# A change to a kernel

A Trainium2 kernel in raw Bass. Each change is traced through the code before it is run; then its result is given, and at the end why.

## The inputs

From the reference program:

~~~python
D_MODEL = 1024
BATCH = 1
SEQ = 1024
DEPTH = 2
N_META = 16
CONV_WIDTH = 4
NORM_EPS = 1e-6
RG_WIDTH = 2 * D_MODEL
RG_BLOCK = 256
RG_BLOCKS = RG_WIDTH // RG_BLOCK
RG_C = 8.0
DN_HEAD_DIM = 128
DN_QK_HEADS = D_MODEL // DN_HEAD_DIM
DN_V_HEADS = 2 * DN_QK_HEADS
DN_QK_WIDTH = DN_QK_HEADS * DN_HEAD_DIM
DN_V_WIDTH = DN_V_HEADS * DN_HEAD_DIM
DN_CONV_CH = 2 * DN_QK_WIDTH + DN_V_WIDTH
DN_PROJ = DN_CONV_CH + DN_V_WIDTH + 4 * DN_V_HEADS
CHUNK = 64
N_A_LAYERS = (DEPTH + 1) // 2
N_B_LAYERS = DEPTH // 2
kernel_name = "hybrid_rglru_gdn_meta_encoder"
_drawn_inputs = setup_inputs
def setup_inputs(seed: int = 0) -> dict:
    key = jax.random.key(seed)
    ks = jax.random.split(key, 16)
    nrm = jax.random.normal
    f32 = jnp.float32
    a0 = jax.random.uniform(ks[8], (N_A_LAYERS, 2, RG_WIDTH), f32, 0.9, 0.999)
    dt = jax.random.uniform(ks[13], (N_B_LAYERS, 2, DN_V_HEADS), f32, 0.001, 0.1)
    return {
        "x": nrm(ks[0], (BATCH, SEQ, D_MODEL), f32),
        "meta_tokens": nrm(ks[1], (N_META, D_MODEL), f32),
        "norm_w": 1.0 + 0.1 * nrm(ks[2], (DEPTH, 2, D_MODEL), f32),
        "rg_w_in": nrm(ks[3], (N_A_LAYERS, D_MODEL, 2 * RG_WIDTH), f32) * D_MODEL ** -0.5,
        "rg_conv_w": nrm(ks[4], (N_A_LAYERS, CONV_WIDTH, RG_WIDTH), f32) * CONV_WIDTH ** -0.5,
        "rg_conv_b": 0.01 * nrm(ks[5], (N_A_LAYERS, RG_WIDTH), f32),
        "rg_gate_w": nrm(ks[6], (N_A_LAYERS, 2, 2, RG_BLOCKS, RG_BLOCK, RG_BLOCK), f32) * RG_BLOCK ** -0.5,
        "rg_gate_b": 0.1 * nrm(ks[7], (N_A_LAYERS, 2, 2, RG_BLOCKS, RG_BLOCK), f32),
        "rg_lambda": jnp.log(a0) - jnp.log1p(-a0),
        "rg_w_out": nrm(ks[9], (N_A_LAYERS, RG_WIDTH, D_MODEL), f32) * RG_WIDTH ** -0.5,
        "dn_w_in": nrm(ks[10], (N_B_LAYERS, D_MODEL, DN_PROJ), f32) * D_MODEL ** -0.5,
        "dn_conv_w": nrm(ks[11], (N_B_LAYERS, CONV_WIDTH, DN_CONV_CH), f32) * CONV_WIDTH ** -0.5,
        "dn_a_log": jnp.log(jax.random.uniform(ks[12], (N_B_LAYERS, 2, DN_V_HEADS), f32, 1.0, 16.0)),
        "dn_dt_bias": jnp.log(jnp.expm1(dt)),
        "dn_norm_w": 1.0 + 0.1 * nrm(ks[14], (N_B_LAYERS, DN_HEAD_DIM), f32),
        "dn_w_out": nrm(ks[15], (N_B_LAYERS, DN_V_WIDTH, D_MODEL), f32) * DN_V_WIDTH ** -0.5,
    }
def setup_inputs(seed=0):
    import zlib
    import numpy as np
    out = dict(_drawn_inputs(seed))
    spreads = {}
    factors = {}
    for name, (base, spread) in spreads.items():
        noise = np.random.default_rng([zlib.crc32(name.encode()), seed]).standard_normal(out[name].shape)
        drawn = base * np.exp(spread * noise) if base else spread * noise
        out[name] = __import__('jax').numpy.asarray(drawn.astype(out[name].dtype))
    for name, factor in factors.items():
        out[name] = (out[name] * factor).astype(out[name].dtype)
    return out
~~~

## The kernel

This version passes the check below. Parts that the changes do not touch are left out, as marked.

~~~python
import math
from contextlib import ExitStack
import numpy as np
import concourse.bass as bass
from concourse import mybir
F32 = mybir.dt.float32
F32R = mybir.dt.float32r
ALU = mybir.AluOpType
ACT = mybir.ActivationFunctionType
P = 128
D = 1024
KT = D // P
SEQ, META = 1024, 16
T = SEQ + META
CH = 104
NC = T // CH
# ... lines 17 to 19 left out
CPB = 4
# ... lines 21 to 24 left out
V_HEADS = 16
EPS = 1e-6
LEVELS = 7
# ... lines 28 to 30 left out
B_NORM, B_CONVB, B_LAM, B_DNNORM = 0, 32, 48, 80
class Phase(ExitStack):
# ... lines 33 to 36 left out
    def semaphore(self, name):
        self.sems.append(self.enter_context(self.nc.semaphore(name)))
        return self.sems[-1]
    @property
    def passed(self):
        if not self._passed:
            self._passed.append(self.semaphore("passed"))
        return self._passed[0]
    def counter(self, name, per=0, start=1, ahead=0, given=0):
        self.counters.append(Sem(self.semaphore(name), per, start, ahead, given))
        return self.counters[-1]
    def block(self):
        if self.counters:
            with self.nc.Block() as block:
                def begin(e, which):
                    for k in self.counters[which::5]:
                        e.sem_inc(k.sem, k.start + k.given)
                block.gpsimd(lambda e: begin(e, 0))
                block.vector(lambda e: begin(e, 1))
                block.scalar(lambda e: begin(e, 2))
                block.tensor(lambda e: begin(e, 3))
                block.sync(lambda e: begin(e, 4))
        return self.programs.enter_context(self.nc.Block())
    def __exit__(self, *exc):
        self.programs.__exit__(*exc)
        if exc[0] is None:
            with self.nc.Block() as block:
                @block.gpsimd
                def _(e):
                    numbers = sorted(sem.num for sem in self.sems)
                    while numbers:
                        k = 1
                        while k < len(numbers) and numbers[k] == numbers[0] + k:
                            k += 1
                        e.sem_clear(range(numbers[0], numbers[0] + k))
                        numbers = numbers[k:]
        return super().__exit__(*exc)
class Sem:
    def __init__(self, sem, per=0, start=1, ahead=0, given=0):
        self.sem, self.per, self.start, self.ahead, self.given = sem, per, start, ahead, given
    def at(self, n, k):
        return n * self.per + (self.start + self.ahead + k)
def build(nc, x, meta_tokens, norm_w, rg_w_in, rg_conv_w, rg_conv_b, rg_gate_w, rg_gate_b, rg_lambda,
          rg_w_out, dn_w_in, dn_conv_w, dn_a_log, dn_dt_bias, dn_norm_w, dn_w_out, out):
    with ExitStack() as top:
        def sb(stack, name, shape, dt=F32, **side):
            return stack.enter_context(nc.sbuf_tensor(name, shape, dt, **side))
        def twin(stack, name, shape):
            at = (nc.sbuf_base + 31) // 32 * 32
# ... lines 86 to 91 stand in the diff
        qk_dram = nc.dram_tensor("qk_scratch", (2 * QK_HEADS, P, T), F32, kind="Internal").ap()
        z_dram = nc.dram_tensor("z_scratch", (V_HEADS, P, T), F32, kind="Internal").ap()
        krow_dram = nc.dram_tensor("krow_scratch", (QK_HEADS, CH, NC * P), F32, kind="Internal").ap()
        vrow_dram = nc.dram_tensor("vrow_scratch", (QK_HEADS, CH, NC * 2 * P), F32, kind="Internal").ap()
        ps = top.enter_context(nc.psum_tensor("ps", [P, 8, 512], F32))
        c = {
            "ident": sb(top, "ident", [P, P]),
            "ones": sb(top, "ones", [P, P]),
            "upto": sb(top, "upto", [CH, 2, CH]),
            "after": sb(top, "after", [CH, 2, CH]),
            "gram_mask": sb(top, "gram_mask", [CH, 2, 2, CH]),
            "level_mask": sb(top, "level_mask", [CH, LEVELS, 2, P], mybir.dt.bfloat16),
            "par": sb(top, "par", [P, 3, P]),
# ... lines 105 to 108 left out
            "eps": sb(top, "eps", [P, 1]),
# ... lines 110 to 113 left out
        y, ysum = (sb(s3, "rgo_y", [P, KT, T], side="right")[:, :, :], sb(s3, "rgo_ysum", [P, T], side="right")[:, :])
        with ExitStack() as s:
            yhi, ylo = tiles(sb(s, "rg_yhi", [P, KT, T], F32R)), twin(s, "rg_ylo", [P, KT, T])
            o_raw, ylo = (tiles(v) for v in ylo)
# ... lines 118 to 130 left out
        out_y, out_ysum, out_sq = (placed("out_" + name, shape, base + 4 * T * at)
                        for name, shape, at in (("y", [P, KT, T], 0), ("ysum", [P, T], KT), ("asq", [P, T], KT + 1)))
        with ExitStack() as s2:
            tables = sb(s2, "tables", [P, 5, 2 * NC * 16])
            t = {name: tables[0:P if name == "gt" else CH, i, :].rearrange("p (d k h) -> p d k h", d=2, k=NC)
                 for i, name in enumerate(("gc", "beta", "eg", "tail", "gt"))}
# ... lines 137 to 139 left out
            with ExitStack() as s:
                room = weight_room(sb, s, "dn")
                yhi, ylo = (tiles(sb(s, name, [P, KT, T], F32R)) for name in ("dn_yhi", "dn_ylo"))
                cols = dn_w_in[0].rearrange("(k p) m -> p k m", p=P)
                with s3:
                    with ExitStack() as s4:
                        ab = {"raw": sb(s4, "ab_raw", [P, KT, 4 * V_HEADS]),
# ... lines 147 to 153 stand in the diff
            dn_chunks(nc, sb, ps, c, t, qk_dram, krow_dram, vrow_dram, z_dram, nq_dram, rows_dram, o_dram, dn_w_out,
# ... lines 155 to 161 stand in the diff
        prow = sb(s, "prow", [P, 3, P])
        ROWS = 7
        hrow = sb(s, "hrow", [CH, ROWS, D])
        junk, ssq, diag = sb(s, "row_sq", [CH, 2, D]), sb(s, "row_ssq", [CH, NC]), sb(s, "row_diag", [CH, 2, CH])
        tmp, work = sb(s, "sp_tmp", [P, 4, 32]), sb(s, "sp_work", [P, 4, 32])
        sem = lambda n: s.semaphore(n)
        par_in, masks, par_t, par_done = sem("par_in"), sem("masks"), sem("par_t"), sem("par_done")
        row_in = [sem(f"row_in{i}") for i in range(ROWS)]
# ... lines 170 to 173 left out
        block = s.block()
        @block.sync
        def _(e):
# ... lines 177 to 186 left out
            for dst, src in loads:
                e.dma_start(dst, src).then_inc(par_in, 16)
            for k in range(NC):
                if k >= ROWS:
                    e.wait_ge(row_t, k - ROWS + 1)
                    e.wait_ge(row_sq, k - ROWS + 1)
# ... lines 193 to 196 left out
                if k == 0:
                    e.dma_start(hrow[0:META, 0, :], meta_tokens).then_inc(row_in[0], 16)
                    e.dma_start(hrow[META:CH, 0, :], x[0, 0:CH - META, :]).then_inc(row_in[0], 16)
                else:
                    e.dma_start(hrow[:, k % ROWS, :], x[0, k * CH - META:(k + 1) * CH - META, :]) \
                        .then_inc(row_in[k % ROWS], 16)
        @block.gpsimd
        def _(e):
# ... lines 205 to 240 left out
        def _(e):
            e.wait_ge(ident_ready, 1)
            e.wait_ge(par_in, 16 * 7)
            for k, rows in enumerate((P, 81, P)):
                ins = e.transpose(ps[:, 6, k * P:k * P + rows], prow[0:rows, k, :],
                                  c["ident"][0:rows, 0:rows])
            ins.then_inc(par_t, 1)
            def row_sums(k):
                e.wait_ge(diag_done, k + 1)
                e.matmul(ps[:, 4 + k // CPB, (k % CPB) * CH:(k % CPB + 1) * CH], c["ones"][0:CH, :], diag[:, k % 2, :],
                         start=True, stop=True).then_inc(row_sum, 1)
            for k in range(NC):
                slot = k % 2
                e.wait_ge(row_in[k % ROWS], 16 * (k // ROWS + 1 + (k % ROWS == 0)))
                if k >= 2:
                    e.wait_ge(row_free, k - 1)
                for b in range(KT):
                    o = ps[:, 2 * slot + b // 4, (b % 4) * CH:(b % 4 + 1) * CH]
                    ins = e.transpose(o, hrow[:, k % ROWS, b * P:(b + 1) * P], c["ident"][0:CH, 0:CH])
                ins.then_inc(row_t, 1)
                if k == 0:
                    e.wait_ge(masks, 2)
                    e.wait_ge(par_done, 3)
                else:
                    row_sums(k - 1)
            row_sums(NC - 1)
        @block.vector
        def _(e):
            for k in range(NC):
                if k == 1:
                    e.wait_ge(act_done, 3)
                    n = softplus(e, work, tmp[:, 1, :], tmp[:, 2, :], lambda i: work[:, i, :], dve_done)
                    e.tensor_scalar(c["rg_half_c"][:, :], work[:, 3, :], -4.0, None, ALU.mult)
                    e.tensor_scalar(c["rg_neg_half_c"][:, :], work[:, 3, :], 4.0, None, ALU.mult) \
                        .then_inc(dve_done, 1)
                    e.wait_ge(dve_done, n + 1)
                e.wait_ge(row_t, k + 1)
                src = ps[:, 2 * (k % 2):2 * (k % 2) + 2, 0:4 * CH].rearrange("p a (b t) -> p a b t", t=CH)
                dst = ht[:, :, k * CH:(k + 1) * CH].rearrange("p (a b) t -> p a b t", b=4)
                e.tensor_copy(dst, src).then_inc(row_free, 1)
                e.wait_ge(row_sq, k + 1)
                if k >= 2:
                    e.wait_ge(row_sum, k - 1)
                e.tensor_scalar(diag[:, k % 2, :], c["ident"][0:CH, 0:CH], ssq[:, k:k + 1], None, ALU.mult) \
                    .then_inc(diag_done, 1)
        @block.scalar
        def _(e):
            n = [0]
            def then(ins):
                n[0] += 1
                ins.then_inc(par_done, 1)
                e.wait_ge(par_done, n[0])
            e.wait_ge(par_t, 1)
            e.wait_ge(masks, 6)
            par = c["par"]
            then(e.activation(par[:, 0, :], ps[:, 6, 0:P], ACT.Copy))
            then(e.activation(par[:, 1, 0:81], ps[:, 6, P:P + 81], ACT.Copy))
            then(e.activation(par[:, 2, :], ps[:, 6, 2 * P:3 * P], ACT.Copy))
            e.activation(c["rg_half_gateb"][:, :], par[:, 0, A_GATEB:A_GATEB + 64], ACT.Copy, scale=0.5)
            e.activation(c["half_dn_norm"][:, :], par[:, 1, B_DNNORM:B_DNNORM + 1], ACT.Copy, scale=0.5)
            lam = par[:, 1, B_LAM:B_LAM + 32]
            e.activation(tmp[:, 0, :], lam, ACT.Abs).then_inc(act_done, 1)
            e.wait_ge(act_done, 1)
            e.activation(tmp[:, 1, :], tmp[:, 0, :], ACT.Exp, scale=-1.0).then_inc(act_done, 1)
            e.activation(tmp[:, 2, :], lam, ACT.Relu, scale=-1.0).then_inc(act_done, 1)
            for k in range(NC):
                e.wait_ge(row_in[k % ROWS], 16 * (k // ROWS + 1 + (k % ROWS == 0)))
                if k >= 2:
                    e.wait_ge(row_sq, k - 1)
                e.activation(junk[:, k % 2, :], hrow[:, k % ROWS, :], ACT.Square, accum_out=ssq[:, k:k + 1]) \
                    .then_inc(row_sq, 1)
# ... lines 312 to 333 left out
def softplus(e, work, expo, relu, at, done):
# ... lines 335 to 340 left out
    then(e.tensor_scalar(z2, expo, 2.0, None, ALU.add))
    then(e.reciprocal(p, z2))
    then(e.tensor_tensor(z, expo, p, ALU.mult))
    then(e.tensor_tensor(z2, z, z, ALU.mult))
    then(e.tensor_scalar(p, z2, 1.0 / 15, None, ALU.mult))
    for k in (13, 11, 9, 7, 5, 3):
        then(e.scalar_tensor_tensor(p, p, 1.0 / k, z2, ALU.add, ALU.mult))
# ... lines 348 to 365 stand in the diff
        added, scaled, stored, hi_done, lo_done = (sem(x) for x in ("added", "scaled", "stored", "hi", "lo"))
        term = sem("term")
# ... lines 368 to 376 stand in the diff
                e.dma_start(first[0][0][:, j, :].rearrange("p (k m) -> p k m", k=KT), first[1][j]) \
                    .then_inc(w_next, 16)
            for k in range(KT) if yt is None else ():
                e.dma_start(h_dram[k], ht[:, k, :]).then_inc(stored, 16)
            if ab:
                e.dma_start(ab["raw"][:, :, :], ab["w"]).then_inc(ab_in, 16)
                for j in range(2):
                    e.dma_start(lead[0][0][:, j, :].rearrange("p (k m) -> p k m", k=KT), lead[1][j]) \
                        .then_inc(w_in[j], 16)
            for k in range(KT) if yt is not None else ():
                e.dma_start(ht[:, k, :], h_dram[k]).then_inc(h_in[k], 16)
# ... lines 388 to 415 stand in the diff
                        e.wait_ge(added, k + 1)
# ... lines 417 to 422 stand in the diff
                    e.activation(dst, src_, ACT.Ln, scale=1.0 / D, bias=c["eps"][:, 0:1]).then_inc(ln_done, 1)
# ... lines 424 to 439 stand in the diff
                n = KT if src is ht else 1
                for k in range(n) if not first else ():
                    if src is ht:
                        e.wait_ge(squared, k + 1)
                    for i, (t0, tn) in enumerate(PIECES):
                        ins = e.matmul(ps[:, 3 * r + i, 0:tn], c["ones"][:, :],
# ... lines 446 to 451 stand in the diff
                    _, whi, wlo = first[0]
                    for b, (t0, tn) in enumerate(EVEN):
                        o, cols = ps[:, 3 * j + b, 0:tn], slice(k * P, (k + 1) * P)
                        e.matmul(o, whi[:, j, cols], yhi[k][:, t0:t0 + tn], start=(k == 0), stop=False)
                        e.matmul(o, whi[:, j, cols], ylo[k][:, t0:t0 + tn], start=False, stop=False)
                        e.matmul(o, wlo[:, j, cols], yhi[k][:, t0:t0 + tn], start=False, stop=(k == KT - 1))
            if ab:
# ... lines 459 to 464 stand in the diff
                    for b, (t0, tn) in AB_PIECES:
                        o = ps[0:4 * V_HEADS, b, 0:tn]
                        e.matmul(o, ab["hi"][:, k, :], yhi[k][:, t0:t0 + tn], start=(k == 0), stop=False)
                        e.matmul(o, ab["hi"][:, k, :], ylo[k][:, t0:t0 + tn], start=False, stop=False)
                        e.matmul(o, ab["lo"][:, k, :], yhi[k][:, t0:t0 + tn], start=False, stop=(k == KT - 1))
                    cols = slice(k * P, (k + 1) * P)
                    for b, (t0, tn) in enumerate(EVEN):
                        o = ps[:, b, 0:tn]
# ... lines 473 to 502 stand in the diff
                                e.wait_ge(lo_done, k - TMP + 1)
                            e.scalar_tensor_tensor(tmp[:, k % TMP, :], ht[:, k, :], w(pre, k), rn[:, r % RN, :],
                                                   ALU.mult, ALU.mult).then_inc(scaled, 1)
                        if k:
                            e.wait_ge(hi_done, k)
                            e.tensor_tensor(ylo[k - 1], tmp[:, (k - 1) % TMP, :], yhi[k - 1], ALU.subtract) \
                                .then_inc(lo_done, 1)
        @block.gpsimd
        def _(e):
            if ab:
                e.wait_ge(ab_in, 16)
                e.tensor_copy(ab["hi"][:, :, :], ab["raw"][:, :, :]).then_inc(ab_hi, 1)
                e.wait_ge(ab_hi, 1)
                e.tensor_tensor(ab["lo"][:, :, :], ab["raw"][:, :, :], ab["hi"][:, :, :], ALU.subtract) \
                    .then_inc(ab_lo, 1)
            for j in range(2) if lead else ():
                raw, hi, lo = lead[0]
                e.wait_ge(w_in[j], 16)
# ... lines 521 to 526 stand in the diff
    return (sb(stack, tag + "_raw", [P, 2, UNIT], **side), sb(stack, tag + "_whi", [P, 2, UNIT], F32R, **side),
            sb(stack, tag + "_wlo", [P, 2, UNIT], F32R, **side))
class Weights:
    def __init__(self, nc, sb, s, tag, parts, act_units=0, ahead=0, room=None, come=0, given=None):
        per = len(parts)
        self.passed = s.passed
        self.parts = parts
        self.raw, self.hi, self.lo = room or weight_room(sb, s, tag)
        given = (2 if room else 0) if given is None else given
# ... lines 536 to 542 left out
        for view, src in pairs:
# ... lines 544 to 561 left out
    def hi_unit(self, e, n, j, tile, used, done, gone=0):
        self.wait_unit(e, n, j, tile, used, gone)
        e.activation(self.hi[:, j % 2, :], self.raw[:, j % 2, :], ACT.Copy).then_inc(done.sem, 1)
def project(e, ps, bank, wt, blocks, moving, first=True, last=True):
# ... lines 566 to 577 left out
def even_parts(ps, bank, row):
    yield ps[:, bank + 1:bank + 3, 0:346], row[:, 348:T].rearrange("p (a t) -> p a t", a=2)
    yield ps[:, bank, 0:348], row[:, 0:348]
def conv_taps(e, acc, xpad, weight, sem, n, base, these=(1, 2, 3)):
# ... lines 582 to 585 left out
def rg_loop(nc, sb, ps, c, yhi, ylo, room, w_in, gate_w, o_dram, w_out, y, ysum, twin, o_raw):
    with Phase(nc) as s:
# ... lines 588 to 592 left out
        asq = sb(s, "asq", [P, T])
# ... lines 594 to 599 left out
        S = lambda name, per=0, start=1: s.counter("rg_" + name, per, start)
        xtile, tile = s.counter("rg_xtile", 2, 1, 0, 2), S("tile", 10, 3)
        masks = s.semaphore("rg_masks")
# ... lines 603 to 613 left out
        o_in = [s.semaphore(f"rgo_o_in{k}") for k in range(WT - 2)]
        hi_done, lo_dve, lo_pool = (s.semaphore("rgo_" + name) for name in ("ohi", "olo_dve", "olo_pool"))
        step, y_out = s.counter("rgo_step", 4, 2), s.counter("rgo_y_out", 4, 3)
        zeroed, half, squared, summed = (s.counter("rgo_" + name, per) for name, per in
                                         (("zeroed", 0), ("half", 1), ("squared", 2), ("summed", 2)))
        block = s.block()
        par = c["par"]
# ... lines 621 to 627 left out
        def _(e):
# ... lines 629 to 684 left out
        def _(e):
# ... lines 686 to 736 left out
        def _(e):
# ... lines 738 to 808 left out
        def _(e):
# ... lines 810 to 818 left out
            def first_taps(n):
# ... lines 820 to 826 left out
                for t in range(2):
                    e.activation(xc[:, t, :], xpad[:, t, 0:T], ACT.Identity, scale=xpar[:, t, 0:1],
                                 bias=xpar[:, t, 1:2]).then_inc(tap0.sem, 1)
# ... lines 830 to 838 left out
            def turn(n, last):
# ... lines 840 to 845 left out
                def decay(i):
                    d, t = DT[i]
                    e.activation(u[:, d, t, :], a[:, d, t, :], ACT.Tanh, scale=gp(t, 2 + d),
                                 bias=gp(t, 2 + d)).then_inc(th_done.sem, 1)
                    e.wait_ge(th_done.sem, th_done.at(n, i + 1))
                    e.activation(a[:, d, t, :], a[:, d, t, :], ACT.Exp, scale=gp(t, d),
                                 bias=gp(t, d)).then_inc(a_done.sem, 1)
# ... lines 853 to 866 left out
                for q in range(8):
# ... lines 868 to 875 left out
                    for src, dst in even_parts(ps, 3 * t, (a, v)[g][:, d, t, :]):
                        e.activation(dst, src, ACT.Tanh, scale=0.5,
                                     bias=gp(t, 4 + 2 * d + g)).then_inc(gate_out.sem, 1)
# ... lines 879 to 906 left out
            with e.Fori(0, KT // 2) as n:
                row = lambda t: y[:, bass.ds(n * 2 + t, 1), :].rearrange("p a t -> p (a t)")
# ... lines 909 to 922 left out
        def _(e):
# ... lines 924 to 1000 left out
def dn_project(nc, sb, ps, c, t, yhi, ylo, room, w_in, row_consts, rows_dram, qk_dram, krow_dram, vrow_dram, z_dram,
               nq_dram):
    AB, HD = 4 * V_HEADS, 2 * V_HEADS
    with Phase(nc) as s:
# ... lines 1005 to 1008 left out
        sq, rn = sb(s, "p_sq", [P, 2, T]), sb(s, "p_rn", [P, 2, T])
# ... lines 1010 to 1021 left out
        spare = ex.rearrange("p k d r i -> p (k d r i)")
# ... lines 1023 to 1031 left out
        sem = lambda n: s.semaphore("ab_" + n)
        consts_in, rows_out, ab_t, act, dve = (sem(n) for n in ("consts_in", "rows_out", "ab_t", "act", "dve"))
        sp, gdone, swap_done, swapped, g_exp = (sem(n) for n in ("sp", "g", "swap_done", "swapped", "g_exp"))
        sums_done, tabs, row_t, row_out, stored = (sem(n) for n in ("sums", "tabs", "row_t", "row_out", "stored"))
        turned_d = lambda v, dd: v[:, slice(None) if dd == 0 else slice(None, None, -1),
                                   dd * V_HEADS:(dd + 1) * V_HEADS]
        S = lambda name, per=0, start=1: s.counter("dp_" + name, per, start)
# ... lines 1039 to 1042 left out
        sq_done, ssum, ln_done, rn_done, normed = (S("sq", 2), S("ssum", 4), S("ln", 4), S("rn", 2),
                                                   S("normed", 2, 2))
        turned, row_done = S("turned", 8), S("row_done", 8)
# ... lines 1046 to 1052 left out
        block = s.block()
        par = c["par"]
# ... lines 1055 to 1060 left out
        def _(e):
# ... lines 1062 to 1133 left out
        def _(e):
            e.memset(xpad[:, :, 0:1], 0.0)
            e.memset(xpad[:, :, T + 1:T + 4], 0.0).then_inc(pad_done.sem, 1)
            def split(n, j):
                wt.split_unit(e, n, j, tile, j - 1)
            def turn(n, last):
                def strengths(*chunks):
                    for k in chunks:
                        e.wait_ge(nb_done.sem, nb_done.at(n, k + 1))
                        for d in range(2):
                            v = nq[k % RING][:, d, 0]
                            ins = e.tensor_tensor(v, v, bcol[:, d, step_of(k, d), :].unsqueeze(2)
                                                  .to_broadcast([CH, 2, CH]), ALU.mult)
                        ins.then_inc(nt_done.sem, 1)
                split(n, 2), split(n, 3), split(n, 4), split(n, 5)
                strengths(0, 1)
                if not last:
                    split(n + 1, 0)
                strengths(2, 3, 4, 5)
                if not last:
                    split(n + 1, 1)
                strengths(6, 7, 8, 9)
            with e.Fori(0, QK_HEADS - 1) as n:
                turn(n, False)
            turn(QK_HEADS - 1, True)
        @block.tensor
        def _(e):
# ... lines 1161 to 1299 left out
        def _(e):
            e.wait_ge(pad_done.sem, pad_done.at(0, 1))
            def turn(n, first=False):
# ... lines 1303 to 1335 left out
                        e.activation(dst, src, ACT.Ln, bias=c["eps"][:, 0:1]).then_inc(ln_done.sem, 1)
                def inverse_norm(i):
                    e.wait_ge(ln_done.sem, ln_done.at(n, 2 * i + 2))
                    e.activation(rn[:, i, :], rn[:, i, :], ACT.Exp, scale=-0.5,
                                 bias=c["q_bias" if i else "k_bias"][:, 0:1]).then_inc(rn_done.sem, 1)
# ... lines 1341 to 1439 left out
        def _(e):
# ... lines 1441 to 1453 left out
                e.scalar_tensor_tensor(swap, c["ident"][0:CH, 0:CH], -2.0, swap, ALU.mult, ALU.add) \
# ... lines 1455 to 1488 left out
            def turn(n, first=False):
# ... lines 1490 to 1537 left out
                def pairs():
# ... lines 1539 to 1541 left out
                    e.tensor_reduce(next_to, near, mybir.AxisListType.X, ALU.add).then_inc(picked.sem, 1)
# ... lines 1543 to 1581 left out
def dn_chunks(nc, sb, ps, c, tabs, qk_dram, krow_dram, vrow_dram, z_dram, nq_dram, rows_dram, o_dram,
# ... lines 1583 to 1586 left out
    SLOTS = LEVELS + 2
# ... lines 1588 to 1591 left out
    with Phase(nc) as s:
# ... lines 1593 to 1595 left out
        sq, rn = sb(s, "sq", [P, 2, 2, 2, CH]), sb(s, "rn", [P, 2, T])
# ... lines 1597 to 1627 left out
        S = lambda name, per=0, start=1: s.counter("dn_" + name, per, start)
# ... lines 1629 to 1638 left out
        sq_done, ssum, sum_out = (S(x, NC, 2) for x in ("sq", "ssum", "sum_out"))
        ln_done, rn_done, scaled, gated = S("ln", 10), S("rn", 10), S("scaled", 10), S("gated", 10)
        o_out = [S(f"o_out{i}", 16, 16) for i in (0, 1)]
        o_in = [s.semaphore(f"dno_o_in{k}") for k in range(12)]
# ... lines 1643 to 1649 stand in the diff
        cs = lambda g, d: slice(chunk(g, d) * CH, (chunk(g, d) + 1) * CH)
        D4 = lambda v: v.rearrange("p (d r) i -> p d r i", d=2)
        par_of = lambda g: g // NC % 2
        def nth(g, i, k):
# ... lines 1654 to 1656 left out
        def late(g):
# ... lines 1658 to 1661 left out
        def period(p, steps, pre, inverse, state, finish, final, extra=lambda *_: None):
# ... lines 1663 to 1695 left out
        def _(e):
# ... lines 1697 to 1719 left out
            def load_systems(n, g):
# ... lines 1721 to 1723 left out
                for d in range(2):
                    src = nq_dram.rearrange("n k c (d x) -> c n k d x", d=2)
                    e.dma_start(nq[:, g % NC, d].rearrange("c q r i -> c (q r i)").unsqueeze(1),
                                src[:, bass.ds(n * 2 + g // NC, 1), chunk(g, d), d, :]).then_inc(nq_in[g % NC].sem, 16)
# ... lines 1728 to 1791 left out
        def _(e):
# ... lines 1793 to 1795 left out
            def make(n):
                def pre(g, l):
# ... lines 1798 to 1856 left out
        def _(e):
# ... lines 1858 to 1864 left out
            def make(n):
# ... lines 1866 to 1950 left out
                def finish(g):
                    e.wait_ge(sq_done.sem, sq_done.at(n, late(g)))
                    e.wait_ge(sum_out.sem, sum_out.at(n, late(g) - 2))
                    e.matmul(ps[:, 4 + late(g) % 2, 0:m4], c["ones"][:, :], sq[:, late(g) % 2].rearrange("p a r i -> p (a r i)"),
                             start=True, stop=True).then_inc(ssum.sem, 1)
# ... lines 1956 to 1977 left out
            for j in range(1, 4):
# ... lines 1979 to 1982 left out
                for i, t in order:
# ... lines 1984 to 1986 left out
                    if j == 3 and (i, t) == (OPU - 1, 0):
                        ins.then_inc(half.sem, 1)
                ins.then_inc(step.sem, 1)
            with e.Fori(1, KT // 2) as n:
                for j in range(4):
# ... lines 1992 to 1995 left out
                    for i, t in order:
                        if j == 0 and i == 0:
                            e.wait_ge(y_out.sem, y_out.at(n, 2 * t - 2))
                        ins = out_product(OPU * j + i, t)
                        if j == 3 and (i, t) == (OPU - 1, 0):
                            ins.then_inc(half.sem, 1)
                    ins.then_inc(step.sem, 1)
        @block.scalar
        def _(e):
            def make(n):
                def inverse(g, l):
# ... lines 2007 to 2012 left out
                    e.activation(zz[:, b, :, :], ps[0:CH, 2 * b + 1, 0:m4], ACT.Copy).then_inc(zev.sem, 1)
                def state(g, piece):
                    i = par_of(g)
                    if piece == 1:
                        e.wait_ge(vm.sem, vm.at(n, g + 1))
                        for m in range(4):
                            ins = e.activation(vn[:, m, :], ps[0:CH, 7, m * P:(m + 1) * P], ACT.Copy,
                                               scale=head["beta"][:, i, m // 2, g % NC, m % 2:m % 2 + 1])
                        ins.then_inc(vn_done.sem, 1)
                    elif piece == 3 and g % NC < PAIRS:
# ... lines 2023 to 2025 left out
                        e.activation(both(g, vo[:, i].rearrange("p r (k i) -> p k r i", i=CH)),
                                     ps[:, 6, 0:m4].rearrange("p (d r i) -> p d r i", d=2, r=2),
                                     ACT.Copy).then_inc(oacc.sem, 1)
                    elif piece == 3:
                        e.wait_ge(oacc.sem, oacc.at(n, g + 1))
                        e.wait_ge(ssum.sem, ssum.at(n, late(g) - 2))
                        e.activation(sq[:, late(g) % 2], both(g, vo[:, i].rearrange("p r (k i) -> p k r i", i=CH)),
                                     ACT.Square).then_inc(sq_done.sem, 1)
                def finish(g):
                    e.wait_ge(ssum.sem, ssum.at(n, late(g)))
                    if g % NC == PAIRS:
                        e.wait_ge(scaled.sem, scaled.at(n, g // NC * 5))
                    e.activation(both(g, rn.rearrange("p r (k i) -> p k r i", i=CH)), ps[:, 4 + late(g) % 2, 0:m4].rearrange("p (a r i) -> p a r i", a=2, r=2),
                                 ACT.Copy).then_inc(sum_out.sem, 1)
                def final(h, l):
                    for at, func, done, kw in ((LN_AT, ACT.Ln, ln_done, dict(scale=1.0 / P, bias=c["eps"][:, 0:1])),
                                               ([SLOTS + x for x in EXP_AT], ACT.Exp, rn_done, dict(scale=-0.5))):
                        if l in at:
# ... lines 2044 to 2046 left out
                            elif func == ACT.Exp:
                                e.wait_ge(ln_done.sem, ln_done.at(n, 5 * h + q + 1))
# ... lines 2049 to 2051 left out
            def out_high(k):
# ... lines 2053 to 2056 left out
                e.activation(o_rows[k][0], o_src[k], ACT.Copy).then_inc(hi_done, 1)
            HIGH_AT = {(8, 1): (0,), (8, 3): (1,), (8, 5): (12,), (8, 7): (13,), (9, 1): (2,), (9, 3): (3,),
                       (10, 6): (4,), (10, 8): (5,), (11, 8): (6, 7)}
            def high_rows(p, l):
                for k in HIGH_AT.get((p, l), ()):
                    out_high(k)
# ... lines 2063 to 2083 stand in the diff
                i = h % 2
                if h:
                    e.wait_ge(vn_done.sem, vn_done.at(n, (h - 2) * NC + NC))
                    e.wait_ge(kt_done.sem, kt_done.at(n, (h - 2) * NC + NC))
                for d in range(2):
                    e.tensor_scalar(head["pair"][:, i, d], tabs["pair"][:, d, :, bass.ds(n * 4 + 2 * h, 2)],
                                    tabs["alone"][:, d:d + 1], None, ALU.add).then_inc(heads.sem, 1)
                for name in ("tail", "gt", "beta", "eg"):
                    src = tabs[name][:, :, :, bass.ds(n * 4 + 2 * h, 2)]
# ... lines 2093 to 2097 left out
            def make(n):
                def pre(g, l):
# ... lines 2100 to 2114 left out
                def inverse(g, l):
# ... lines 2116 to 2124 left out
                    elif l == LEVELS:
                        e.tensor_tensor(pp[:, b, l % 2, :, :], Y4, eye, ALU.add).then_inc(yev.sem, 1)
# ... lines 2127 to 2129 left out
                    else:
# ... lines 2131 to 2133 left out
                        e.tensor_tensor(tb[:, b, :, :], ps[0:CH, 2 * b + 1, 0:m4].rearrange("p (m i) -> p m i", m=4),
                                        uu[:, b, :, :].bitcast(F32), ALU.add).then_inc(tb_done.sem, 1)
                def state(g, piece):
# ... lines 2137 to 2159 left out
                    elif piece == 3 and k >= PAIRS:
                        e.wait_ge(om.sem, om.at(n, g + 1))
                        src = ps[:, 6, 0:m4].rearrange("p (d r i) -> p d r i", d=2, r=2)
                        dst = both(g, vo[:, i].rearrange("p r (k i) -> p k r i", i=CH))
                        e.wait_ge(oacc.sem, oacc.at(n, g))
                        e.tensor_tensor(dst, dst, src, ALU.add).then_inc(oacc.sem, 1)
                def final(h, l):
# ... lines 2167 to 2169 left out
                    e.wait_ge(rn_done.sem, rn_done.at(n, 5 * h + q + 1))
# ... lines 2171 to 2183 left out
            program(e, tables, make, low_rows)
            for k in (8, 9, 10, 11, 14, 15):
                out_low(k)
            e.memset(ysum, 0.0).then_inc(zeroed.sem, 1)
# ... lines 2188 to 2194 stand in the diff
_INS = ["x", "meta_tokens", "norm_w", "rg_w_in", "rg_conv_w", "rg_conv_b", "rg_gate_w", "rg_gate_b",
        "rg_lambda", "rg_w_out", "dn_w_in", "dn_conv_w", "dn_a_log", "dn_dt_bias", "dn_norm_w", "dn_w_out"]
def kernel(**inputs):
    import concourse.bacc as bacc
# ... lines 2199 to 2201 left out
    for name in _INS:
        a = np.ascontiguousarray(inputs[name])
        arrays[f"in_{name}"] = a
        args.append(nc.dram_tensor(f"in_{name}", a.shape, mybir.dt.from_np(a.dtype), kind="ExternalInput").ap())
# ... lines 2206 to 2209 left out
~~~

## The check

Each version is built for the chip and then run in the instruction-level simulator with its race detector on. The run must end, and the outputs must be finite and agree with the reference within bounds. A version can fail by a data race, a semaphore race, a deadlock, NaN or inf, wrong values, a read of memory that it has not written, or a refusal by the build. The simulator fills memory that was never written with NaN and refuses most reads of bytes that still belong to an earlier tile.

## Change 1, to the kernel above

~~~diff
--- before.py
+++ after.py
@@ -86,6 +86,7 @@
             return sb(stack, name, shape), nc.alloc_sbuf_tensor_at(name + "_r", shape, F32R, offset=at)
         tiles = lambda v: [v[:, k, :] for k in range(v.shape[1])]
         h_dram = nc.dram_tensor("h_scratch", (KT, P, T), F32, kind="Internal").ap()
+        ht_dram = nc.dram_tensor("ht_scratch", (NC, CH, D), F32, kind="Internal").ap()
         o_dram = nc.dram_tensor("o_scratch", (WT, P, T), F32, kind="Internal").ap()
         rows_dram = nc.dram_tensor("rows_scratch", (2, 2 * V_HEADS, T), F32, kind="Internal").ap()
         nq_dram = nc.dram_tensor("nq_scratch", (QK_HEADS, NC, CH, 8 * CH), F32, kind="Internal").ap()
@@ -147,7 +148,7 @@
                               "hi": sb(s4, "ab_hi", [P, KT, 4 * V_HEADS], F32R),
                               "lo": sb(s4, "ab_lo", [P, KT, 4 * V_HEADS], F32R),
                               "w": cols[:, :, 3 * W:3 * W + 4 * V_HEADS]}
-                        norms(nc, sb, ps, c, "n1", h_dram, y, ysum, 1, 2, yhi, ylo, ab=ab,
+                        norms(nc, sb, ps, c, "n1", h_dram, y, ysum, 1, 2, yhi, ylo, ab=ab, ht_dram=ht_dram,
                               lead=(room, [cols[:, :, at:at + P] for at in FIRST_COLUMNS]))
                 dn_project(nc, sb, ps, c, t, yhi, ylo, room, dn_w_in, (dn_dt_bias, dn_a_log), rows_dram, qk_dram,
                            krow_dram, vrow_dram, z_dram, nq_dram)
@@ -155,7 +156,7 @@
                       placed, base, out_y[:, :, :], out_ysum[:, :], out_sq[:, :])
         with ExitStack() as s:
             sb(s, "out_held", [P, KT + 2, T])
-            norms(nc, sb, ps, c, "n2", h_dram, out_y[:, :, :], out_ysum[:, :], 3, None, None, None, out)
+            finish(nc, sb, ps, c, ht_dram, out_y[:, :, :], out_ysum[:, :], out)
 def setup(nc, sb, ps, c, x, meta_tokens, norm_w, rg_conv_w, rg_conv_b, rg_gate_b, rg_lambda,
           dn_conv_w, dn_norm_w, ht, first):
     with Phase(nc) as s:
@@ -348,18 +349,20 @@
     then(e.scalar_tensor_tensor(p, p, 1.0, z, ALU.add, ALU.mult))
     then(e.scalar_tensor_tensor(at(3), p, 2.0, relu, ALU.mult, ALU.add))
     return n[0]
-def norms(nc, sb, ps, c, tag, h_dram, yt, ysum, post, pre, yhi, ylo, out=None, h=None, ab=None, first=None,
-          lead=None):
+def norms(nc, sb, ps, c, tag, h_dram, yt, ysum, post, pre, yhi, ylo, h=None, ab=None, first=None, lead=None,
+          ht_dram=None):
     par = c["par"]
     with Phase(nc) as s:
         ht = sb(s, tag + "_h", [P, KT, T]) if h is None else h
         sq = sb(s, tag + "_sq", [P, 2, T])
         RN, TMP = (1, 3) if lead else (2, 4)
         rn = sb(s, tag + "_rn", [P, RN, T])
-        tmp = sb(s, tag + "_tmp", [P, TMP, T]) if pre is not None else None
-        ROWS = 4
-        orow = sb(s, tag + "_orow", [CH, ROWS, D]) if out is not None else None
-        groups = ((0, NC),) if out is None else ((0, NC // 2), (NC // 2, NC))
+        tmp = sb(s, tag + "_tmp", [P, TMP, T])
+        if lead:
+            spare = tmp[:, :, :].rearrange("p a t -> p (a t)")
+            late = sq[:, :, :].rearrange("p a t -> p (a t)")
+            hrow = [v[0:CH, at:at + NC * P].rearrange("p (c f) -> p c f", f=P) for v, at in
+                    [(spare, k % 2 * NC * P) for k in range(KT - 1)] + [(late, 0)]]
         sem = lambda n: s.semaphore(tag + n)
         h_in = [sem(f"h_in{k}") for k in range(KT)]
         squared, summed, ln_done, rn_done = sem("squared"), sem("summed"), sem("ln"), sem("rn")
@@ -368,9 +371,9 @@
         w_in, w_hi, w_lo = [sem("w_in0"), sem("w_in1")], sem("w_hi"), sem("w_lo")
         w_next = sem("w_next")
         ab_in, ab_hi, ab_lo = (sem(x) for x in ("ab_in", "ab_hi", "ab_lo"))
-        turned, row_done, out_done = sem("turned"), sem("row_done"), [sem(f"out{b}") for b in range(ROWS)]
+        turned, row_done = sem("turned"), sem("row_done")
         block = s.block()
-        rounds = ([yt] if yt is not None else []) + ([ht] if pre is not None else [])
+        rounds = ([yt] if yt is not None else []) + [ht]
         @block.sync
         def _(e):
             for j in range(2) if first else ():
@@ -388,28 +391,26 @@
             if yt is None:
                 e.wait_ge(stored, 16 * KT)
                 e.wait_ge(w_next, 32)
-            elif pre is not None:
+            else:
                 for k in range(KT):
-                    e.wait_ge(added, k + 1)
-                    e.dma_start(h_dram[k], ht[:, k, :]).then_inc(stored, 16)
+                    e.wait_ge(row_done, 2 * k + 2)
+                    e.dma_start(ht_dram.rearrange("c t f -> t c f")[:, :, k * P:(k + 1) * P], hrow[k]).then_inc(stored, 16)
                 for j in range(2, 4):
                     e.wait_ge(w_lo, j - 1)
                     e.dma_start(lead[0][0][:, j % 2, :].rearrange("p (k m) -> p k m", k=KT), lead[1][j]) \
                         .then_inc(w_next, 16)
                 e.wait_ge(stored, 16 * KT)
                 e.wait_ge(w_next, 32)
-            if out is not None:
-                for k in range(NC):
-                    e.wait_ge(row_done, k + 1)
-                    if k == 0:
-                        e.dma_start(out[0, 0:CH - META, :], orow[META:CH, 0, :]).then_inc(out_done[0], 16)
-                    else:
-                        e.dma_start(out[0, k * CH - META:(k + 1) * CH - META, :], orow[:, k % ROWS, :]) \
-                            .then_inc(out_done[k % ROWS], 16)
-                for b in range(ROWS):
-                    e.wait_ge(out_done[b], 16 * len(range(b, NC, ROWS)))
         @block.scalar
         def _(e):
+            def rows_out(k):
+                e.wait_ge(turned, k + 1)
+                if 2 <= k < KT - 1:
+                    e.wait_ge(stored, 16 * (k - 1))
+                e.activation(hrow[k][:, 0:8, :].rearrange("p (a c) f -> p a (c f)", a=2), ps[0:CH, 0:2, :], ACT.Copy) \
+                    .then_inc(row_done, 1)
+                e.activation(hrow[k][:, 8:NC, :].rearrange("p c f -> p (c f)"), ps[0:CH, 2, 0:2 * P], ACT.Copy) \
+                    .then_inc(row_done, 1)
             for r, src in enumerate(rounds):
                 for k in range(KT) if src is ht and not first else ():
                     if yt is not None:
@@ -417,6 +418,8 @@
                     if k >= 2:
                         e.wait_ge(summed, r + k - 1)
                     e.activation(sq[:, k % 2, :], src[:, k, :], ACT.Square).then_inc(squared, 1)
+                    if k:
+                        rows_out(k - 1)
                 if not first:
                     e.wait_ge(summed, r + KT if src is ht else 1)
                 for src_, dst in halves(ps, 4 if first else 3 * r, rn[:, r % RN, :]):
@@ -424,16 +427,11 @@
                 e.wait_ge(ln_done, 2 * (r + 1))
                 e.activation(rn[:, r % RN, :], rn[:, r % RN, :], ACT.Exp, scale=-0.5).then_inc(rn_done, 1)
                 if src is ht:
+                    if lead:
+                        rows_out(KT - 1)
                     for k in range(KT):
                         e.wait_ge(scaled, k + 1)
                         e.activation(yhi[k], tmp[:, k % TMP, :], ACT.Copy).then_inc(hi_done, 1)
-            if out is not None:
-                for k in range(NC):
-                    e.wait_ge(turned, k + 1)
-                    if k >= ROWS:
-                        e.wait_ge(out_done[k % ROWS], 16 * (k // ROWS))
-                    e.activation(orow[:, k % ROWS, :].rearrange("p (a n) -> p a n", a=2),
-                                 ps[0:CH, 4 + 2 * (k % 2):6 + 2 * (k % 2), :], ACT.Copy).then_inc(row_done, 1)
         @block.tensor
         def _(e):
             for r, src in enumerate(rounds):
@@ -446,6 +444,12 @@
                                        sq[:, k % 2, t0:t0 + tn] if src is ht else ysum[:, t0:t0 + tn],
                                        start=(k == 0), stop=(k == n - 1))
                     ins.then_inc(summed, 1)
+                    if src is ht:
+                        e.wait_ge(row_done, 2 * k)
+                        for i in range(NC):
+                            ins = e.transpose(ps[0:CH, i // CPB, i % CPB * P:(i % CPB + 1) * P],
+                                              ht[:, k, i * CH:(i + 1) * CH], c["ident"][:, :])
+                        ins.then_inc(turned, 1)
             for k in range(KT) if first else ():
                 e.wait_ge(lo_done, k + 1)
                 for j in range(2):
@@ -459,6 +463,7 @@
                 _, whi, wlo = lead[0]
                 e.wait_ge(ab_lo, 1)
                 e.wait_ge(w_lo, 1)
+                e.wait_ge(row_done, 2 * KT)
                 e.wait_ge(ln_done, 4)
                 for k in range(KT):
                     e.wait_ge(lo_done, k + 1)
@@ -473,30 +478,21 @@
                         e.matmul(o, whi[:, 0, cols], yhi[k][:, t0:t0 + tn], start=(k == 0), stop=False)
                         e.matmul(o, whi[:, 0, cols], ylo[k][:, t0:t0 + tn], start=False, stop=False)
                         e.matmul(o, wlo[:, 0, cols], yhi[k][:, t0:t0 + tn], start=False, stop=(k == KT - 1))
-            if out is not None:
-                for k in range(NC):
-                    e.wait_ge(added, KT * (1 + k // (NC // 2)))
-                    if k >= 2:
-                        e.wait_ge(row_done, k - 1)
-                    for b in range(KT):
-                        ins = e.transpose(ps[0:CH, 4 + 2 * (k % 2) + b // 4, (b % 4) * P:(b % 4 + 1) * P],
-                                          ht[:, b, k * CH:(k + 1) * CH], c["ident"][:, :])
-                    ins.then_inc(turned, 1)
         @block.vector
         def _(e):
             for r, src in enumerate(rounds):
                 e.wait_ge(rn_done, r + 1)
                 w = lambda j, k: par[:, 1, B_NORM + j * KT + k:B_NORM + j * KT + k + 1]
                 if src is yt:
-                    for i, (c0, c1) in enumerate(groups):
-                        v = slice(c0 * CH, c1 * CH)
-                        for k in range(KT):
-                            e.scalar_tensor_tensor(yt[:, k, v], yt[:, k, v], w(post, k), rn[:, r % RN, v],
-                                                   ALU.mult, ALU.mult).then_inc(term, 1)
-                            e.wait_ge(term, KT * i + k + 1)
-                            e.wait_ge(h_in[k], 16)
-                            e.tensor_tensor(ht[:, k, v], ht[:, k, v], yt[:, k, v], ALU.add).then_inc(added, 1)
+                    for k in range(KT):
+                        e.scalar_tensor_tensor(yt[:, k, :], yt[:, k, :], w(post, k), rn[:, r % RN, :],
+                                               ALU.mult, ALU.mult).then_inc(term, 1)
+                        e.wait_ge(term, k + 1)
+                        e.wait_ge(h_in[k], 16)
+                        e.tensor_tensor(ht[:, k, :], ht[:, k, :], yt[:, k, :], ALU.add).then_inc(added, 1)
                 else:
+                    if lead:
+                        e.wait_ge(stored, 16 * (KT - 1))
                     for k in range(KT + 1):
                         if k < KT:
                             if k >= TMP:
@@ -521,6 +517,52 @@
                 e.tensor_copy(hi[:, j, :], raw[:, j, :]).then_inc(w_hi, 1)
                 e.wait_ge(w_hi, j + 1)
                 e.tensor_tensor(lo[:, j, :], raw[:, j, :], hi[:, j, :], ALU.subtract).then_inc(w_lo, 1)
+def finish(nc, sb, ps, c, ht_dram, y, ysum, out):
+    with Phase(nc) as s:
+        ht, rn = sb(s, "fin_h", [CH, NC, D]), sb(s, "fin_rn", [CH, 2, NC])
+        sem = lambda n: s.semaphore("fin_" + n)
+        h_in = [sem(f"h_in{k}") for k in range(NC)]
+        summed, ln_done, rn_done, turned, added, stored = (sem(n) for n in ("summed", "ln", "rn", "turned", "added", "stored"))
+        block = s.block()
+        SLOTS = 3
+        @block.sync
+        def _(e):
+            for k in range(NC):
+                e.dma_start(ht[:, k, :], ht_dram[k]).then_inc(h_in[k], 16)
+            for k in range(NC):
+                e.wait_ge(added, k + 1)
+                if k == 0:
+                    e.dma_start(out[0, 0:CH - META, :], ht[META:CH, 0, :]).then_inc(stored, 16)
+                else:
+                    e.dma_start(out[0, k * CH - META:(k + 1) * CH - META, :], ht[:, k, :]).then_inc(stored, 16)
+            e.wait_ge(stored, 16 * NC)
+        @block.tensor
+        def _(e):
+            for k in range(NC):
+                ins = e.matmul(ps[0:CH, 7, k:k + 1], ysum[:, k * CH:(k + 1) * CH], c["ones"][:, 0:1], start=True, stop=True)
+            ins.then_inc(summed, 1)
+            for k in range(NC):
+                if k >= SLOTS:
+                    e.wait_ge(added, k - SLOTS + 1)
+                for b in range(KT):
+                    ins = e.transpose(ps[0:CH, 2 * (k % SLOTS) + b // 4, (b % 4) * P:(b % 4 + 1) * P],
+                                      y[:, b, k * CH:(k + 1) * CH], c["ident"][:, :])
+                ins.then_inc(turned, 1)
+        @block.scalar
+        def _(e):
+            e.wait_ge(summed, 1)
+            e.activation(rn[:, 0, :], ps[0:CH, 7, 0:NC], ACT.Ln, scale=1.0 / D, bias=c["eps"][0:CH, 0:1]).then_inc(ln_done, 1)
+            e.wait_ge(ln_done, 1)
+            e.activation(rn[:, 1, :], rn[:, 0, :], ACT.Exp, scale=-0.5).then_inc(rn_done, 1)
+        @block.vector
+        def _(e):
+            e.wait_ge(rn_done, 1)
+            for k in range(NC):
+                e.wait_ge(h_in[k], 16)
+                e.wait_ge(turned, k + 1)
+                v = ht[:, k, :].rearrange("p (a n) -> p a n", a=2)
+                e.scalar_tensor_tensor(v, ps[0:CH, 2 * (k % SLOTS):2 * (k % SLOTS) + 2, :], rn[:, 1, k:k + 1], v,
+                                       ALU.mult, ALU.add).then_inc(added, 1)
 def hold(e, passed):
     e.sem_inc(passed, 1)
 def weight_room(sb, stack, tag, **side):
@@ -1643,7 +1685,7 @@
         hi_done, lo_done = s.semaphore("dno_ohi"), s.semaphore("dno_olo")
         step, y_out = s.counter("dno_step", 4, 2), s.counter("dno_y_out", 4, 3)
         zeroed, half, squared, summed = (s.counter("dno_" + name, per) for name, per in
-                                         (("zeroed", 0), ("half", 1), ("squared", 2), ("summed", 2)))
+                                         (("zeroed", 0), ("half", 1), ("squared", 4), ("summed", 2)))
         block = s.block()
         two = lambda b, m: twos[:, b, m * CH:(m + 1) * CH]
         chunk = lambda g, d: (g % NC if d == 0 else NC - 1 - g % NC)
@@ -2063,21 +2105,18 @@
             program(e, nothing, make, high_rows)
             for k in (8, 9, 10, 11, 14, 15):
                 out_high(k)
-            with e.Fori(0, KT // 2) as n:
-                row = lambda t: y[:, bass.ds(n * 2 + t, 1), :].rearrange("p a t -> p (a t)")
+            w = lambda k: c["par"][:, 1, B_NORM + 3 * KT + k:B_NORM + 3 * KT + k + 1]
+            for n in range(KT // 2):
                 for t in range(2):
                     if t == 0:
                         e.wait_ge(half.sem, half.at(n, 1))
                     else:
                         e.wait_ge(step.sem, step.at(n, 4))
-                    for src, dst in even_parts(ps, 3 * t, row(t)):
-                        hold(e, s.passed)
-                        e.activation(dst, src, ACT.Copy).then_inc(y_out.sem, 1)
-                for t in range(2):
-                    e.wait_ge(y_out.sem, y_out.at(n, 2 * t + 2))
                     e.wait_ge(summed.sem, summed.at(n, t))
-                    hold(e, s.passed)
-                    e.activation(asq, row(t), ACT.Square).then_inc(squared.sem, 1)
+                    for src, dst in even_parts(ps, 3 * t, asq):
+                        e.activation(dst, src, ACT.Square).then_inc(squared.sem, 1)
+                    for src, dst in even_parts(ps, 3 * t, y[:, 2 * n + t, :]):
+                        e.activation(dst, src, ACT.Copy, scale=w(2 * n + t)).then_inc(y_out.sem, 1)
         @block.vector
         def _(e):
             def tables(n, h):
@@ -2188,7 +2227,7 @@
             e.wait_ge(zeroed.sem, zeroed.at(0, 1))
             with e.Fori(0, KT // 2) as n:
                 for t in range(2):
-                    e.wait_ge(squared.sem, squared.at(n, t + 1))
+                    e.wait_ge(squared.sem, squared.at(n, 2 * t + 2))
                     e.wait_ge(summed.sem, summed.at(n, t))
                     e.tensor_tensor(ysum, ysum, asq, ALU.add).then_inc(summed.sem, 1)
 _OUT = (1, SEQ, D)
~~~

### Trace

1. Hunks in order.
 - `build`: new DRAM scratch `ht_dram` (10, 104, 1024). `n1` receives it, and the `n2` call becomes `finish`.
 - `norms`: `out`, `orow`, `groups` and `out_done` go. `hrow` views are laid over `tmp` and `sq`.
 - `norms` sync: stores `hrow[k]` into `ht_dram`, incrementing `stored`, in place of the store to `h_dram`.
 - `norms` scalar: `rows_out` copies PSUM banks 0 to 2 into `hrow`.
 - `norms` tensor: ten transposes per k into banks 0 to 2, plus a wait `row_done` 16 before the `ab` matmuls.
 - `norms` vector: whole-row residual add, and a wait on `stored` 112.
 - `finish`: new phase using banks 0 to 5 and 7.
 - `dn_chunks`: `squared` per 2 becomes 4. The scalar `Fori` is unrolled, squares are taken from PSUM, and `y` is scaled by the norm weight.

2. Which calls take the new branches? The first call has `first` set and no `lead`, so the loops guarded by `not first` and the `if lead` branches are skipped. `rows_out` therefore runs only in `n1`, where `hrow` exists. The call of the first phase is left out. `n1` passes by keyword.

3. Do the `hrow` views fit? `TMP` is 3, so `spare` holds 3 × 1040 = 3120 elements. One view is 10 × 128 = 1280, at 0 or 1280, ending at 2560. `late` holds 2080 and `hrow[7]` uses 0 to 1280. Rows 0:104 suit CH = 104. In `rows_out` the first copy takes 8 × 128 = 1024 elements from banks 0 and 1 and the second takes 2 × 128 from bank 2. These match the transposes, which put chunk i in bank i // 4. Sizes close.

4. Can the transposes hit a bank in use? Round 0 puts its sums in banks 0 to 2 and scalar reads them by Ln. The transposes for k = 0 come after `squared` 1, which follows `added` 1, `rn_done` 1 and `ln_done` 2, so the Ln reads are complete. Round 1 sums use banks 3 to 5. For k = 3, `e.wait_ge(row_done, 2 * k)` = 6 means `rows_out(0)` to `rows_out(2)`, two increments each, have left the banks. Before the `ab` matmuls comes `row_done` 16. These accesses are ordered.

5. Does scalar cycle with tensor? At k = 1, scalar squares row 1 and then `rows_out(0)` waits `turned` 1. Tensor needs only `squared` 1 and `row_done` 0 for that. At k = 7, `rows_out(6)` waits `turned` 7, which needs `row_done` 12, from `rows_out(5)`. `rows_out(7)` stands after the Exp. It needs `turned` 8, which needs `row_done` 14, already given. It writes into `sq` after `summed` 9, so all matmul reads of `sq` are done. Vector waits `stored` 112, which needs DMAs up to `hrow[6]`, independent of vector. No cycle.

6. How is the reuse of the two `tmp` slots guarded? `hrow[2]` lies on `hrow[0]`. Scalar has
 `if 2 <= k < KT - 1: e.wait_ge(stored, 16 * (k - 1))`,
 so k = 2 waits `stored` >= 16, meant to stand for DMA 0. Sync does, for every k,
 `e.wait_ge(row_done, 2 * k + 2)` and then the `dma_start(...).then_inc(stored, 16)`.
 There is one semaphore for all eight transfers.

7. Can an increment other than DMA 0's meet that first wait? `rows_out(1)` precedes `rows_out(2)` on scalar and raises `row_done` to 4. Sync issues DMA 1 at `row_done` 4 without waiting for DMA 0. Nothing keeps DMA 1 from being in flight with DMA 0 while scalar sits at `stored` >= 16. The value 16 can come from DMA 0's 16, from DMA 1's 16, or from a mixture. The Trainium skill's page DMA: Bandwidth & Descriptors states that completion is not FIFO per issuing engine, and that two in-flight DMAs sharing one semaphore can satisfy a wait before the earlier one has landed; it asks for one semaphore per in-flight slot. The wait is thus met by different increments.

8. Middle and last trips. At k = 4 the wait is 48, for DMAs 0 to 2, while DMA 3 may already be issued at `row_done` 8. At k = 6 the wait is 80 for DMAs 0 to 4 while DMA 5 is in flight. Vector waits 112 for DMAs 0 to 6; `rows_out(7)` comes after `rn_done`, and DMA 7, at `row_done` 16, may also be running, so its increments can stand in for DMA 6's. Every partial wait on `stored` is ambiguous. The consequence in memory is that scalar or vector could overwrite an `hrow` slot still being read by its store.

9. Is there an order from elsewhere? The only waits between the DMAs on sync are on `row_done`; the wait on `stored` at 16 × 8 comes after all are issued. No line orders DMA k − 1 after DMA k − 2. By contrast the removed output code used `out_done[b]` per row slot, and `row_in` in `setup` is per slot. The suspicion stands.

10. `finish`. `h_in[k]` is one per chunk; `stored` is waited for only at 160, the full total. The slots 0 to 2 use banks 0 to 5, with `added` k − 2 before reuse, and bank 7 is read by Ln after `summed` 1. `ht_dram` is fully written, since `n1` ends sync on `stored` 128. `scalar_tensor_tensor` has one PSUM input, which VectorE allows. The norm weight is already in `y`, while `ysum` holds unscaled squares: y·w·rn + h is the right sum. META rows 0 to 15 are dropped for chunk 0 by `ht[META:CH, 0, :]`.

11. `dn_chunks` tail. Each t gives two squares, hence 4 per n; vector waits `squared.at(n, 2 * t + 2)`, the sum of both. `asq` is rewritten only after `summed.at(n, t)`, the prior add. The `y_out` increments still number 4 per n, and each copy stands behind its square on scalar's FIFO. The remaining users of `s.passed` are in left-out lines. These counts agree.

12. Weighing. The arithmetic, sizes, bank use and other counts hold. The fault is the shared `stored` semaphore with partial waits while two stores are in flight, first met at `rows_out(2)`. The detector should see it in the wait itself, on any schedule; the overwrite of a slot being read is its possible consequence and ranks below. The forecast is a semaphore race.

Verdict before the run: it fails with a semaphore race (chance of passing: 12 in 100).

### Result

The version failed with a semaphore race.

~~~text
SemaphoreRace: Activation (I-3559) waits for semaphore $225 n1stored >= 16, which can be met by SP (I-3513) (incremented it to 16) and also by SP (I-3515) (incremented it to 32): on hardware the wait may pass after either.
~~~

## Trying a fix

Steps 6 to 8 found this. I-3559 waits at k = 2 in `rows_out`; I-3513 and I-3515 are the stores of `hrow[0]` and `hrow[1]`, which raise `n1stored` to 16 and 32. Each buffer needs its own semaphore, the vector's wait included.

~~~diff
--- before.py
+++ after.py
@@ -373,4 +373,5 @@
         ab_in, ab_hi, ab_lo = (sem(x) for x in ("ab_in", "ab_hi", "ab_lo"))
         turned, row_done = sem("turned"), sem("row_done")
+        row_stored = [sem(f"row_stored{i}") for i in range(3)]
         block = s.block()
         rounds = ([yt] if yt is not None else []) + [ht]
@@ -395,10 +396,12 @@
                 for k in range(KT):
                     e.wait_ge(row_done, 2 * k + 2)
-                    e.dma_start(ht_dram.rearrange("c t f -> t c f")[:, :, k * P:(k + 1) * P], hrow[k]).then_inc(stored, 16)
+                    e.dma_start(ht_dram.rearrange("c t f -> t c f")[:, :, k * P:(k + 1) * P], hrow[k]) \
+                        .then_inc(row_stored[k % 2 if k < KT - 1 else 2], 16)
                 for j in range(2, 4):
                     e.wait_ge(w_lo, j - 1)
                     e.dma_start(lead[0][0][:, j % 2, :].rearrange("p (k m) -> p k m", k=KT), lead[1][j]) \
                         .then_inc(w_next, 16)
-                e.wait_ge(stored, 16 * KT)
+                for i, count in enumerate((KT // 2, KT // 2 - 1, 1)):
+                    e.wait_ge(row_stored[i], 16 * count)
                 e.wait_ge(w_next, 32)
         @block.scalar
@@ -407,5 +410,5 @@
                 e.wait_ge(turned, k + 1)
                 if 2 <= k < KT - 1:
-                    e.wait_ge(stored, 16 * (k - 1))
+                    e.wait_ge(row_stored[k % 2], 16 * (k // 2))
                 e.activation(hrow[k][:, 0:8, :].rearrange("p (a c) f -> p a (c f)", a=2), ps[0:CH, 0:2, :], ACT.Copy) \
                     .then_inc(row_done, 1)
@@ -493,5 +496,6 @@
                 else:
                     if lead:
-                        e.wait_ge(stored, 16 * (KT - 1))
+                        e.wait_ge(row_stored[0], 16 * (KT // 2))
+                        e.wait_ge(row_stored[1], 16 * (KT // 2 - 1))
                     for k in range(KT + 1):
                         if k < KT:
~~~

Store k of a `tmp` slot is issued only after `rows_out(k)`, which has waited for store k - 2, so each semaphore has one store in flight. The slots end at 64 and 48, and `hrow[7]` has a third semaphore ending at 16, so the vector's waits count only their own stores. Three semaphores replace four removed ones. The remaining risk is a second fault in `finish` or in the unrolled tail of `dn_chunks`, whose neighbours are left out. Chance of passing: 82 in 100.

The patched version passed the check.

The run confirms that with one semaphore per buffer the race is gone, and that no second fault showed in `finish` or in the tail of `dn_chunks`; the patched version was not run on a chip. The patch cures the fault. It gives up nothing of the change: two stores may still be in flight together, one per `tmp` slot. `stored` stays in use only for the first call's `h_dram` stores, where just the full total is waited for.

## Why change 1 failed

The deciding rule is in the message and in the Trainium skill's page DMA: Bandwidth & Descriptors: completion is not FIFO per issuing engine, and two DMAs in flight on one semaphore can fill an earlier one's count. Before the change `n1` waited only for the full total of `stored`, and the output rows had one `out_done[b]` per slot. By that page a chip could be harmed: scalar could overwrite a slot that a store is still reading.

The trace in hindsight. The forecast was right. Steps 6 to 8 decided it, and they hold: one semaphore, partial waits, and stores issued on `row_done` alone. Step 8's values recount correctly: 48 at k = 4, 80 at k = 6, 112 on vector.

The result settles the doubt about the shared semaphore. The patched version shows that what steps 4, 10 and 11 cleared, the banks, `finish` and the `squared` counts, raises no fault in the simulator. Step 2's first call and step 11's other users of `s.passed` rested on left-out lines.

To carry over. When a change stores from reused buffer slots with several DMAs on one semaphore, check whether a wait for part of the total can be met by a later store already issued. The wait is safe where each increment that it does not count is ordered after the wait, or after the increments that it counts. One semaphore per in-flight store gives that order, and a wait for the full total leaves no increment uncounted.
